# A change to a kernel

A Trainium2 kernel in raw Bass. Each change is traced through the code before it is run; then its result is given, and at the end why.

## The inputs

From the reference program:

~~~python
D_MODEL = 1024
BATCH = 1
SEQ = 512
DEPTH = 1
DEC_BATCH = 8
DEC_SEQ = 4
PAST_LEN = 4096
PAGE_SIZE = 128
D_MIX = D_MODEL
D_MLSTM = D_MIX // 2
MH = 4
DH = D_MLSTM // MH
D_S5 = D_MIX // 4
S5_CH = 16
S5_G = D_S5 // S5_CH
S5_P = 64
D_CONV = D_MIX - D_MLSTM - D_S5
CONV_W = 3
D_FF = ((8 * D_MODEL // 3 + 127) // 128) * 128
CHUNK = 64
EPS = 1e-6
SPLIT_SIZES = (D_MLSTM, D_MLSTM, D_MLSTM, D_MLSTM, MH, MH, D_S5, D_CONV, D_CONV, D_CONV)
PROJ_W = sum(SPLIT_SIZES)
kernel_name = "hymba_style_mlstm_s5_shortconv_macaron"
_drawn_inputs = setup_inputs
def setup_inputs(seed: int = 0) -> dict:
    key = jax.random.key(seed)
    ks = jax.random.split(key, 32)
    f32 = jnp.float32
    nrm = lambda k, shp, s: jax.random.normal(k, shp, f32) * s
    L = DEPTH
    a_im = jnp.broadcast_to(jnp.pi * jnp.arange(S5_P, dtype=f32), (L, S5_G, S5_P))
    fg_base = jnp.broadcast_to(jnp.linspace(3.0, 6.0, MH, dtype=f32), (L, MH))
    return {
        "x_prompt": nrm(ks[0], (BATCH, SEQ, D_MODEL), 1.0),
        "x_sample": nrm(ks[1], (DEC_BATCH, DEC_SEQ, D_MODEL), 1.0),
        "state_mlstm_C": nrm(ks[2], (L, DEC_BATCH, MH, DH, DH), 0.1),
        "state_mlstm_n": nrm(ks[3], (L, DEC_BATCH, MH, DH), 0.1),
        "state_mlstm_m": nrm(ks[4], (L, DEC_BATCH, MH), 0.5),
        "state_s5_re": nrm(ks[5], (L, DEC_BATCH, S5_G, S5_P), 0.5),
        "state_s5_im": nrm(ks[6], (L, DEC_BATCH, S5_G, S5_P), 0.5),
        "state_conv": nrm(ks[7], (L, DEC_BATCH, CONV_W - 1, D_CONV), 1.0),
        "ffn1_w1": nrm(ks[8], (L, D_MODEL, D_FF), D_MODEL ** -0.5),
        "ffn1_w3": nrm(ks[9], (L, D_MODEL, D_FF), D_MODEL ** -0.5),
        "ffn1_w2": nrm(ks[10], (L, D_FF, D_MODEL), D_FF ** -0.5),
        "ffn2_w1": nrm(ks[11], (L, D_MODEL, D_FF), D_MODEL ** -0.5),
        "ffn2_w3": nrm(ks[12], (L, D_MODEL, D_FF), D_MODEL ** -0.5),
        "ffn2_w2": nrm(ks[13], (L, D_FF, D_MODEL), D_FF ** -0.5),
        "norm_g": 1.0 + nrm(ks[14], (L, 6, D_MODEL), 0.02),
        "w_in": nrm(ks[15], (L, D_MODEL, PROJ_W), D_MODEL ** -0.5),
        "ig_bias": nrm(ks[16], (L, MH), 0.1),
        "fg_bias": fg_base + nrm(ks[17], (L, MH), 0.1),
        "s5_a_re": -0.5 + nrm(ks[18], (L, S5_G, S5_P), 0.01),
        "s5_a_im": a_im + nrm(ks[19], (L, S5_G, S5_P), 0.01),
        "s5_log_dt": jax.random.uniform(ks[20], (L, S5_G), f32, math.log(0.001), math.log(0.1)),
        "s5_b_re": nrm(ks[21], (L, S5_G, S5_P, S5_CH), (2 * S5_CH) ** -0.5),
        "s5_b_im": nrm(ks[22], (L, S5_G, S5_P, S5_CH), (2 * S5_CH) ** -0.5),
        "s5_c_re": nrm(ks[23], (L, S5_G, S5_CH, S5_P), (2 * S5_P) ** -0.5),
        "s5_c_im": nrm(ks[24], (L, S5_G, S5_CH, S5_P), (2 * S5_P) ** -0.5),
        "s5_d": nrm(ks[25], (L, D_S5), 1.0),
        "w_glu": nrm(ks[26], (L, D_S5, D_S5), D_S5 ** -0.5),
        "conv_w": nrm(ks[27], (L, CONV_W, D_CONV), CONV_W ** -0.5),
        "mix_g": 1.0 + nrm(ks[28], (L, D_MIX), 0.02),
        "w_out": nrm(ks[29], (L, D_MIX, D_MODEL), D_MIX ** -0.5),
    }
def setup_inputs(seed=0):
    import zlib
    import numpy as np
    out = dict(_drawn_inputs(seed))
    spreads = {}
    factors = {}
    for name, (base, spread) in spreads.items():
        noise = np.random.default_rng([zlib.crc32(name.encode()), seed]).standard_normal(out[name].shape)
        drawn = base * np.exp(spread * noise) if base else spread * noise
        out[name] = __import__('jax').numpy.asarray(drawn.astype(out[name].dtype))
    for name, factor in factors.items():
        out[name] = (out[name] * factor).astype(out[name].dtype)
    return out
~~~

## The kernel

This version passes the check below. Parts that the changes do not touch are left out, as marked.

~~~python
from contextlib import ExitStack
import numpy as np
import concourse.bass as bass
from concourse import mybir
F32 = mybir.dt.float32
F32R = mybir.dt.float32r
I32 = mybir.dt.int32
ALU = mybir.AluOpType
ACT = mybir.ActivationFunctionType
P = 128
D_MODEL, SEQ, DEC_BATCH, DEC_SEQ = 1024, 512, 8, 4
MH, DH, S5_G, S5_P, S5_CH, D_CONV, CONV_W = 4, 128, 16, 64, 16, 256, 3
D_FF = 2816
EPS = 1e-6
TS = DEC_BATCH * DEC_SEQ
T = SEQ + TS
HALF = T // 2
KD = D_MODEL // P
FT = D_FF // P
PARTS = (8, 8, 6)
assert sum(PARTS) == FT
UNIT = KD * P
NT = SEQ // P
NTT = NT + 1
LAST = T - P
SJ = S5_G * S5_P // P
CH = SEQ // 2
WBLK = [sum(SEQ - P * i for i in range(j)) for j in range(NT + 1)]
# ... lines 29 to 31 left out
M_GATE, M_U, M_Q, M_K, M_V, M_CG, M_HC, M_BG, M_O, M_END = 0, 1, 3, 7, 11, 15, 17, 19, 21, 25
FFN_UNITS = 2 * FT + KD * len(PARTS)
MIX_BASE = FFN_UNITS
OUT_BASE = MIX_BASE + M_END
FFN2_BASE = OUT_BASE + KD
PRM = {}
# ... lines 38 to 55 left out
def build(nc, A):
    with ExitStack() as ctx:
# ... lines 58 to 64 left out
        def sem(name):
            return ctx.enter_context(nc.semaphore(name))
        ps = ctx.enter_context(nc.psum_tensor("ps", [P, 8, 512], F32))
        psf = ps[:].rearrange("p b c -> p (b c)")
        x = sb("x", [P, KD, T])
        xh = sb("xh", [P, KD, T], F32R)
        xl = sb("xl", [P, KD, T], F32R)
# ... lines 72 to 74 left out
        act_t = sb("act_t", [P, 2, T])
        dve_t = sb("dve_t", [P, 2, T])
# ... lines 77 to 84 left out
        stat = sb("stat", [P, 64])
# ... lines 86 to 101 left out
        ut = mix("ut", 2, T)
# ... lines 103 to 110 left out
        cg = mix("cg", 2, T)
        zp = mix("zp", 2, SEQ + 2)
        zs = mix("zs", 2, DEC_BATCH, DEC_SEQ + 2)
        gl = mix("gl", 2, T)
        mbc_at = arena_at + 4 * used[0]
        mbc = mix("mbc", MH, T)
# ... lines 117 to 130 left out
        cst2 = sb("cst2", [P, NCST2], at=cg_at)
        sel, tpos = cst2[:, 0:MH * P], cst2[:, MH * P:]
# ... lines 133 to 138 stand in the diff
        vw = sb("vw", [P, 2, NT, P + 1], at=y_at + 4 * 3072)
        qs = sb("qs", [P, TS], at=y_at + 4 * 4104)
# ... lines 141 to 147 left out
        prm_ = {n: prm[:, a:b] for n, (a, b) in PRM.items()}
        cst_ = {n: cst[:, a:b] for n, (a, b) in CST.items()}
        ident, ones = cst_["ident"], cst_["ones"]
        norm_g = prm_["norm_g"].rearrange("p (n k) -> p n k", n=6)
# ... lines 152 to 154 left out
        h0 = prm_["h0"].rearrange("p (r j b) -> p r j b", r=2, j=SJ)
        conv0 = prm_["conv0"].rearrange("p (c b w) -> p c b w", c=2, w=2)
# ... lines 157 to 162 stand in the diff
            return t.rearrange("p (a c) -> p a c", a=2)
        def pair(b):
# ... lines 165 to 170 stand in the diff
        hi_done = sem("hi_done")
        split_done = sem("split_done")
        unit_used = sem("unit_used")
        xf_ready = sem("xf_ready")
        xh_ready = sem("xh_ready")
        xl_ready = sem("xl_ready")
        a_ready = sem("a_ready")
        bc_evac = sem("bc_evac")
# ... lines 179 to 185 left out
        xsq_ready = sem("xsq_ready")
        xsq_used = sem("xsq_used")
        xacc_ready = sem("xacc_ready")
        x_new = sem("x_new")
        stat_done = sem("stat_done")
        var_ready = sem("var_ready")
        std_ready = sem("std_ready")
        rcol_ready = sem("rcol_ready")
        bc_done = sem("bc_done")
# ... lines 195 to 197 left out
        x_in = [sem(f"x_in{i}") for i in range(4)]
# ... lines 199 to 205 left out
        e_sin = sem("e_sin")
# ... lines 207 to 212 stand in the diff
        bu_s = sem("bu_s")
        bus_evac = sem("bus_evac")
        hs_ready = sem("hs_ready")
        mb_done = sem("mb_done")
        mb_evac = sem("mb_evac")
# ... lines 218 to 227 left out
        glu_sig = sem("glu_sig")
        outb_ready = sem("outb_ready")
        conv_used = sem("conv_used")
        outc_ready = sem("outc_ready")
        nat_done = sem("nat_done")
        nat_evac = sem("nat_evac")
        d_ready = sem("d_ready")
        w_exp = sem("w_exp")
        w_ready = sem("w_ready")
        sc_done = sem("sc_done")
        p_ready = sem("p_ready")
# ... lines 239 to 252 left out
        def _(spe):
# ... lines 254 to 282 left out
            spe.dma_start(prm[:, gains.stop:], A["prm"][:, gains.stop:]).then_inc(prm_in, 16)
            spe.dma_start(cst2[:], A["cst2"]).then_inc(prm_in, 16)
            ffn(0, 0)
            for i in range(M_END):
# ... lines 287 to 293 stand in the diff
                    spe.wait_ge(prod_ready, SJ)
                    spe.dma_start(cs[:], A["cT"]).then_inc(cs_in, 16)
                    spe.wait_ge(s5_out, 1)
# ... lines 297 to 319 left out
        def _(act):
# ... lines 321 to 345 left out
            def ffn(f, u0, hb, yb, qb, before, inputs):
                prev = before
                for p, n in enumerate(PARTS):
# ... lines 349 to 365 left out
                        split(u0 + 3, (u0 + 1) % 2, half(3))
# ... lines 367 to 373 stand in the diff
                        for c in range(4):
# ... lines 375 to 397 left out
                    yb += KD
# ... lines 399 to 409 stand in the diff
                wait()
                if n >= 2:
                    act.wait_ge(xsq_used, n - 1)
                nc.scalar.activation(act_t[:, n % 2], src, ACT.Square).then_inc(xsq_ready, 1)
            def hi_part(kk):
                e = cnt["xs"]
                cnt["xs"] += 1
# ... lines 417 to 441 stand in the diff
                    act.wait_ge(split_done, 2)
                    sqrt_table()
                act.wait_ge(x_in[kk // 2], 16)
# ... lines 445 to 451 left out
# ... lines 452 to 503 stand in the diff
            def weights(h):
                act.wait_ge(d_ready, h + 1)
                nc.scalar.activation(wgt[:, h, 0:WBLK[NT]], wgt[:, h, 0:WBLK[NT]], ACT.Exp, scale=-1.0).then_inc(w_exp, 1)
                nc.scalar.activation(wgt[0:TS, h, WBLK[NT]:], wgt[0:TS, h, WBLK[NT]:], ACT.Exp, scale=-1.0).then_inc(w_exp, 1)
            def natural(h):
# ... lines 509 to 512 left out
                nc.scalar.copy(vn[:, h], ps[:, 5, :].rearrange("p (a d) -> p a d", a=NT)).then_inc(nat_evac, 1)
            for s in range(2, M_END + 2):
                if s < M_END:
                    mix_split(s)
# ... lines 517 to 524 stand in the diff
                        nc.scalar.copy(bus[:, :, g::4], ps[:, 4 + g, 0:4 * TS].rearrange("p (r j t) -> p r j t", r=2, t=TS))\
                            .then_inc(bus_evac, 1)
# ... lines 527 to 533 stand in the diff
                    nc.scalar.copy(sbc[:], sv[:, 1]).then_inc(mb_evac, 1)
                    nc.scalar.copy(cols[:, 0:52], ps[:, 5, 0:52]).then_inc(mb_evac, 1)
                    nc.scalar.copy(cols[0:TS, 52:60], ps[0:TS, 5, 52:60]).then_inc(mb_evac, 1)
# ... lines 537 to 546 left out
            for m in range(2):
                act.wait_ge(glu_done, m + 1)
                act.wait_ge(conv_used, 4)
                nc.scalar.activation(halves(act_t[:, m]), pair(6 if m == 0 else 4), ACT.Sigmoid).then_inc(glu_sig, 1)
# ... lines 551 to 566 stand in the diff
                    hi_part(3 + h)
                if h < MH:
                    square(mbc[:, h], lambda: act.wait_ge(hso_ready, h + 1))
# ... lines 570 to 586 left out
        def _(dve):
            V = nc.vector
            chain = [0]
            def link(ins):
                chain[0] += 1
                ins.then_inc(dve_chain, 1)
                dve.wait_ge(dve_chain, chain[0])
# ... lines 594 to 624 left out
            def ffn(f, u0, hb, yb, qb, before, inputs, between=lambda p, n: None):
                prev = before
                for p, n in enumerate(PARTS):
# ... lines 628 to 672 left out
                    prev = [lambda yb=yb, p=p, last=last, u1=u1: down_evac(6, 0, yb, qb, u1 + 6, p, last, 0),
                            lambda yb=yb, p=p, last=last, u1=u1: down_evac(7, 1, yb, qb, u1 + 7, p, last, 2)]
                    u0 = u1 + KD
# ... lines 676 to 688 stand in the diff
                V.tensor_tensor(xl[:, kk], dve_t[:, e % 2], xh[:, kk].bitcast(F32), ALU.subtract).then_inc(xl_ready, 1)
            def scaled(tiles):
                last = None
                for kk, write in tiles:
                    e = cnt["xs"]
                    cnt["xs"] += 1
                    if e >= 2:
                        dve.wait_ge(xh_ready, e - 1)
                        dve.wait_ge(xl_ready, e - 1)
                    write(dve_t[:, e % 2])
                    if last:
# ... lines 700 to 712 stand in the diff
                                       ALU.subtract).then_inc(xl_ready, 1)
                cnt["xs"] += 1
            def token_scale(bank, width, at):
                n = cnt["norm"]
                cnt["norm"] += 1
                dve.wait_ge(stat_done, n + 1)
# ... lines 719 to 725 stand in the diff
            def ffn_scale(bank):
                n = cnt["norm"]
                cnt["norm"] += 1
                dve.wait_ge(stat_done, n + 1)
# ... lines 730 to 737 stand in the diff
                scale()
                bc = psf[:, 4 * 512:4 * 512 + T]
                for kk in range(KD + 1):
                    if kk < KD:
                        note(V.tensor_tensor(y[:, kk], y[:, kk], bc, ALU.mult))
                        done = chain[0]
                    if kk:
                        dve.wait_ge(dve_chain, before)
                        V.scalar_tensor_tensor(x[:, kk - 1], y[:, kk - 1], gpost[:, g, kk - 1:kk], x[:, kk - 1],
                                               ALU.mult, ALU.add).then_inc(x_new, 1)
                    if kk > 1:
                        after_x(kk - 2)
                    before = done
                after_x(KD - 1)
# ... lines 752 to 813 left out
            lo_part(MIX_BASE, MIX_BASE % 2)
# ... lines 815 to 835 stand in the diff
                    step(V.tensor_tensor(row(R_G), row(R_G), row(R_B), ALU.subtract))
                    step(V.tensor_copy(row(R_GM), row(R_G)))
# ... lines 838 to 842 left out
                    step(V.tensor_tensor(bt(R_GM), bt(R_G), bt(R_M)[:, :, DEC_SEQ - 1:].to_broadcast([MH, DEC_BATCH, DEC_SEQ]),
                                         ALU.subtract))
# ... lines 845 to 850 stand in the diff
                e_im = ei[:, j].unsqueeze(1).to_broadcast([P, 2, CH])
                if j == 0:
                    dve.wait_ge(f_ready, 1)
                else:
                    dve.wait_ge(xrot_ready, 2 * j)
                two = lambda t: t.rearrange("p (a c) -> p a c", a=2)
                xr, xi = two(ps[:, 4, :]), two(ps[:, 5, :])
                for n, (a, b) in enumerate(((xr, e_re), (xi, e_im), (xi, e_re), (xr, e_im))):
                    V.tensor_tensor(two(rot[:, n]), a, b, ALU.mult).then_inc(rot_ready, 1)
            def s5_scan(j):
# ... lines 861 to 888 left out
            def exponents(h):
# ... lines 890 to 899 left out
# ... lines 900 to 906 stand in the diff
                note(V.tensor_tensor(zp[:, c, 2:], cg[:, c, 0:SEQ], act_t[:, c, 0:SEQ], ALU.mult))
# ... lines 908 to 919 left out
# ... lines 920 to 926 stand in the diff
                V.memset(stat[:, 54:55], 0.0).then_inc(outc_ready, 1)
# ... lines 928 to 940 stand in the diff
                if s == 22:
                    dve.wait_ge(ys_done, SJ)
# ... lines 943 to 954 left out
                if s in (M_BG + 2, M_BG + 3):
                    conv_out(s - M_BG - 2)
# ... lines 957 to 977 stand in the diff
# ... lines 978 to 983 left out
            def add_memory(h, half):
# ... lines 985 to 987 left out
                dst = cs[:, h, b0:b0 + 4]
                V.tensor_tensor(dst, ps[:, 7, :].rearrange("p (b d) -> p b d", b=4), dst, ALU.add).then_inc(cps_used, 1)
            sample_q(0)
            for h in range(MH + 1):
# ... lines 992 to 999 left out
                if h >= 1:
                    n = cnt["norm"]
                    cnt["norm"] += 1
                    dve.wait_ge(stat_done, n + 1)
                    link(V.tensor_tensor(stat[:, 0:NTT], ps[:, 6, 0:NTT], stat[:, 40:40 + NTT], ALU.mult))
                    V.tensor_scalar(stat[:, 0:NTT], stat[:, 0:NTT], 1.0 / DH, EPS, ALU.mult, ALU.add).then_inc(var_ready, 1)
                if h < MH:
# ... lines 1007 to 1018 stand in the diff
# ... lines 1019 to 1058 left out
            def link(ins):
                chain[0] += 1
                ins.then_inc(pool_chain, 1)
                pool.wait_ge(pool_chain, chain[0])
# ... lines 1063 to 1230 left out
        def _(pe):
            mm = nc.tensor.matmul
            cnt = {"norm": 0, "sq": 0, "post": 0, "bc": 0, "acc": 0}
            def unit(par, bank, n, a_hi, a_lo, wait_k=None):
                for kk in range(n):
                    if wait_k:
                        wait_k(kk)
                    for i, (w, a) in enumerate(((wh, a_hi), (wh, a_lo), (wl, a_hi))):
                        for s in range(2):
                            last = mm(ps[:, bank + s, 0:HALF], w[par][:, kk * P:(kk + 1) * P],
                                      a[:, kk, s * HALF:(s + 1) * HALF], start=(kk == 0 and i == 0),
                                      stop=(kk == n - 1 and i == 2))
                last.then_inc(unit_used, 1)
            def ffn(u0, hb, yb, e0):
# ... lines 1245 to 1249 left out
                for p, n in enumerate(PARTS):
                    if p == 0:
                        up(u0, hb, 0, lambda kk: pe.wait_ge(xl_ready, e0 + kk + 1))
# ... lines 1253 to 1259 stand in the diff
                    with pe.Fori(1 if p == 0 else 0, n // 2) as i:
# ... lines 1261 to 1270 left out
                                 (lambda kk: pe.wait_ge(h_lo, hb + kk + 1)) if c == 0 else None)
# ... lines 1272 to 1281 stand in the diff
                pe.wait_ge(xsq_ready, cnt["sq"] + 1)
                token_sums(act_t[:, cnt["sq"] % 2], bank, i == 0, i == n - 1).then_inc(xsq_used, 1)
                cnt["sq"] += 1
# ... lines 1285 to 1319 stand in the diff
                ins.then_inc(mb_done, 1)
            def gate_turn():
                pe.wait_ge(mb_evac, 1)
                for r, src in enumerate((R_M, R_F)):
                    for h in range(MH):
                        at = (r * MH + h) * TS
# ... lines 1326 to 1331 left out
                for a in range(NTT):
                    lo = P * a if a < NT else LAST
# ... lines 1334 to 1343 left out
            def bu(j):
                if j == 0:
                    pe.wait_ge(mb_evac, 5)
                else:
                    pe.wait_ge(rot_ready, 4 * j)
                a = slice(32 * (j % 4), 32 * (j % 4) + 32)
                for bank, mat in ((4, "re"), (5, "im")):
                    ins = mm(ps[:, bank, :], bbd[mat][a, j // 4, :], ut[a, j // 4, 0:SEQ], start=True, stop=True)
                ins.then_inc(bu_done, 1)
            def s5_y(j):
                pe.wait_ge(hst_ready, j + 1)
                a = slice(32 * (j % 4), 32 * (j % 4) + 32)
                for r in range(2):
                    ins = mm(ps[a, 6 + j // 4, :], cbd[:, r, j, :], hst[:, r], start=(r == 0), stop=(r == 1))
                ins.then_inc(ys_done, 1)
            def s5_y_sample():
                pe.wait_ge(hs_ready, 1)
                pe.wait_ge(rot_ready, 4 * SJ)
                for j in range(SJ):
                    a = slice(32 * (j % 4), 32 * (j % 4) + 32)
                    for r in range(2):
                        ins = mm(ps[a, 4, (j // 4) * TS:(j // 4 + 1) * TS], cbd[:, 2 + r, j, :], hs[:, r, j],
                                 start=(r == 0), stop=(r == 1))
                ins.then_inc(yss_done, 1)
            def turn(h):
# ... lines 1369 to 1372 left out
                    nc.tensor.transpose(ps[:, 4, a * P:(a + 1) * P], k[:, h, a * P:(a + 1) * P], ident)
# ... lines 1374 to 1390 stand in the diff
            for m in range(2):
# ... lines 1392 to 1394 left out
                bank = 6 if m == 0 else 4
                wg = prm_["w_glu"].rearrange("p (k c) -> p k c", k=2)
                for kk in range(2):
                    for s in range(2):
                        ins = mm(ps[:, bank + s, 0:HALF], wg[:, kk, m * P:(m + 1) * P], gl[:, kk, s * HALF:(s + 1) * HALF],
                                 start=(kk == 0), stop=(kk == 1))
                ins.then_inc(glu_done, 1)
            pe.wait_ge(glu_sig, 1)
            for h in range(MH):
                nc.tensor.transpose(ps[0:TS, 6, h * P:(h + 1) * P], k[:, h, SEQ:], ident)
# ... lines 1405 to 1429 stand in the diff
                        c = slice(b * DEC_SEQ, (b + 1) * DEC_SEQ)
                        ins = mm(ps[:, 5, c], cs[:, h, b], qs[:, c], start=(b == 0), stop=False, skip_group_check=True)
                    ins.then_inc(inter_done, 1)
                    pe.wait_ge(st_evac, h)
                    pe.wait_ge(vw_ready, h + 1)
# ... lines 1435 to 1448 stand in the diff
                    own = wgt[0:TS, h, WBLK[NT]:]
                    mm(ps[:, 5, 0:TS], sn[0:TS, 1, h], own[:, P - TS:], start=False, stop=True, skip_group_check=True)
                    for a in range(NT):
                        for jb in range(a + 1):
                            at = WBLK[jb] + P * (a - jb)
                            mm(ps[:, 5, TS + a:TS + a + 1], wgt[:, h, at:at + P], ones, start=False, stop=(jb == a),
                               skip_group_check=True)
# ... lines 1456 to 1463 stand in the diff
                        mm(ps[:, 7, 0:P + 1], kn[:, h, a], vw[:, h % 2, a], start=(a == 0), stop=(a == NT - 1))
                    mm(ps[:, 7, P + 8:P + 8 + DEC_BATCH], sn[0:TS, 0, h], wkm[0:TS, h], start=True, stop=True)\
                        .then_inc(st_done, 1)
            for m in range(KD):
# ... lines 1468 to 1477 stand in the diff
    return w.reshape(rows, P, cols, P).transpose(2, 1, 0, 3).reshape(cols, P, rows * P)
# ... lines 1479 to 1514 left out
    at = np.cumsum([0, dm, dm, dm, dm, MH, MH, 256, 256, 256, 256])
# ... lines 1516 to 1573 left out
~~~

## The check

Each version is built for the chip and then run in the instruction-level simulator with its race detector on. The run must end, and the outputs must be finite and agree with the reference within bounds. A version can fail by a data race, a semaphore race, a deadlock, NaN or inf, wrong values, a read of memory that it has not written, or a refusal by the build. The simulator fills memory that was never written with NaN and refuses most reads of bytes that still belong to an earlier tile.

## Change 1, to the kernel above

~~~diff
--- before.py
+++ after.py
@@ -133,6 +133,7 @@
         acc = sb("acc", [P, T], at=mbc_at)
         bcs = sb("bcs", [P, T], at=mbc_at + 4 * T)
         pst = sb("pst", [P, MH, P + 1], at=hs_at)
+        msc = dve_t[:, 0]
         rows = sb("rows", [P, 8, T], at=y_at)
         kn = sb("kn", [P, MH, NT, P], at=y_at)
         sn = sb("sn", [P, 2, MH, P], at=y_at + 4 * 2048)
@@ -157,6 +158,7 @@
         n0 = prm_["n0"].rearrange("p (h b) -> p h b", h=MH)
         m0 = prm_["m0"][0:MH, :]
         R_G, R_F, R_E, R_B, R_GM, R_M, R_KEEP, R_BND = range(8)
+        S5_STEP = (11, 12, 13, 14, 16, 17, 18, 19)
         R_IN = 24
         LRE, DT, THETA, MAG, FF, FHI, FLO, IDEN, AR, AI, FRE, FIM, S0, S1, S2, S3, S4, S5 = range(18)
         def halves(t):
@@ -165,6 +167,8 @@
             return ps[:, b:b + 2, 0:HALF]
         def row(r, a=0, b=T):
             return rows[0:MH, r, a:b]
+        def cols_of(at, norms=1):
+            return stat[:, at:at + 8 * norms].rearrange("p (n c) -> p n c", n=norms)[:, :, 0:NTT]
         def starts(ap):
             return ap[:, SEQ:T:DEC_SEQ]
         raw_full = [sem(f"raw_full{i}") for i in range(2)]
@@ -207,6 +211,7 @@
         e_ready = sem("e_ready")
         f_ready = sem("f_ready")
         t_evac = sem("t_evac")
+        o_ready = sem("o_ready")
         ga = sem("ga")
         gv = sem("gv")
         masks_ready = sem("masks_ready")
@@ -287,7 +292,7 @@
                 u = MIX_BASE + i
                 load(u, u % 2, A["win"][i])
                 if i == 9:
-                    spe.wait_ge(gv, 13)
+                    spe.wait_ge(gv, 14)
                     spe.dma_start(A["o_m"], row(R_E, SEQ - 1, T)).then_inc(m_out, 16)
                 if i == 22:
                     spe.wait_ge(hst_ready, SJ)
@@ -367,7 +372,7 @@
                     else:
                         root()
                         split(u0 + 3, (u0 + 1) % 2, half(3))
-                        scales_out()
+                        scales_out(bcs[:])
                         silu(hb, 0)
                     hidden_hi(hb, 0, 0)
                     with act.Fori(1, n // 2) as i:
@@ -399,11 +404,11 @@
                 return prev
             def sqrt_table():
                 nc.scalar.activation(stat[0:1, 62:63], stat[0:1, 62:63], ACT.Sqrt)
-            def root(w=NTT):
+            def root(norms=1):
                 n = cnt["norm"]
                 cnt["norm"] += 1
                 act.wait_ge(var_ready, n + 1)
-                nc.scalar.activation(stat[:, 8:8 + w], stat[:, 0:w], ACT.Sqrt).then_inc(std_ready, 1)
+                nc.scalar.activation(cols_of(16, norms), cols_of(0, norms), ACT.Sqrt).then_inc(std_ready, 1)
             def square(src, wait):
                 n = cnt["sq"]
                 cnt["sq"] += 1
@@ -417,25 +422,16 @@
                 cnt["xf"] += 1
                 act.wait_ge(xf_ready, cnt["xf"])
                 nc.scalar.copy(xh[:, kk], dve_t[:, e % 2]).then_inc(xh_ready, 1)
-            def pre_norm(n_x):
-                for kk in range(KD):
-                    if n_x is None:
-                        square(x[:, kk], lambda: act.wait_ge(x_in[kk // 2], 16))
-                    else:
-                        square(x[:, kk], lambda: act.wait_ge(x_new, n_x + kk + 1))
-                root()
-                for kk in range(KD):
-                    hi_part(kk)
             def inputs(g, ready):
                 for kk in range(KD):
                     ready(kk)
                     nc.scalar.activation(xh[:, kk], x[:, kk], ACT.Copy, scale=norm_g[:, g, kk:kk + 1]).then_inc(xh_ready, 1)
                     cnt["xs"] += 1
                     square(x[:, kk], lambda: None)
-            def scales_out():
+            def scales_out(dst):
                 cnt["bc"] += 1
                 act.wait_ge(bc_done, cnt["norm"])
-                nc.scalar.copy(bcs[:], psf[:, 6 * 512:6 * 512 + T]).then_inc(bc_evac, 1)
+                nc.scalar.copy(dst, psf[:, 6 * 512:6 * 512 + T]).then_inc(bc_evac, 1)
             def x_loaded(kk):
                 if kk == 0:
                     act.wait_ge(gain_in, 16)
@@ -452,52 +448,18 @@
             tail[1]()
             mix_split(1)
             root()
-            pre_norm(0)
-            def evac(i, dst, func=ACT.Copy, scale=1.0):
-                act.wait_ge(unit_used, MIX_BASE + i + 3)
-                b = 2 * (i % 2)
-                nc.scalar.activation(halves(dst), pair(b), func, scale=scale).then_inc(t_evac, 1)
-            def tile(i):
-                if i == M_GATE:
-                    act.wait_ge(unit_used, MIX_BASE + 3)
-                    act.wait_ge(x_new, KD)
-                    nc.scalar.activation(halves(row(R_G)), ps[0:MH, 0:2, 0:HALF], ACT.Identity,
-                                         bias=prm_["gate_b"][0:MH, 0:1]).then_inc(ga, 1)
-                    nc.scalar.copy(halves(row(R_F)), ps[32:32 + MH, 0:2, 0:HALF]).then_inc(ga, 1)
-                    act.wait_ge(ga, 2)
-                    nc.scalar.copy(stat[0:1, 63:64], stat[0:1, 0:1]).then_inc(t_evac, 1)
-                elif i < M_Q:
-                    evac(i, ut[:, i - M_U])
-                elif i < M_K:
-                    evac(i, q[:, i - M_Q])
-                elif i < M_V:
-                    evac(i, k[:, i - M_K], scale=DH ** -0.5)
-                elif i < M_CG:
-                    if i == M_V:
-                        act.wait_ge(hs_ready, 1)
-                    evac(i, v[:, i - M_V])
-                elif i < M_HC:
-                    evac(i, cg[:, i - M_CG])
-                elif i < M_O:
-                    n = i - M_HC
-                    if n >= 2:
-                        act.wait_ge(conv_used, n - 1)
-                    evac(i, act_t[:, n % 2])
-                else:
-                    h = i - M_O
-                    act.wait_ge(d_ready, MH)
-                    evac(i, mbc[:, h], ACT.Sigmoid)
+            inputs(2, lambda kk: act.wait_ge(x_new, kk + 1))
             def gates(s):
-                if s == 3:
-                    act.wait_ge(gv, 1)
-                    nc.scalar.activation(row(R_E), row(R_F), ACT.Abs).then_inc(ga, 1)
-                    act.wait_ge(ga, 3)
-                    nc.scalar.activation(row(R_E), row(R_E), ACT.Exp, scale=-1.0).then_inc(ga, 1)
                 if s == 4:
                     act.wait_ge(gv, 2)
+                    nc.scalar.activation(row(R_E), row(R_F), ACT.Abs).then_inc(ga, 1)
+                    act.wait_ge(ga, 1)
+                    nc.scalar.activation(row(R_E), row(R_E), ACT.Exp, scale=-1.0).then_inc(ga, 1)
+                if s == 5:
+                    act.wait_ge(gv, 3)
                     nc.scalar.activation(row(R_E), row(R_E), ACT.Ln).then_inc(ga, 1)
-                if s == 5:
-                    act.wait_ge(gv, 13)
+                if s == 6:
+                    act.wait_ge(gv, 14)
                     nc.scalar.activation(row(R_GM), row(R_GM), ACT.Exp).then_inc(ga, 1)
                     nc.scalar.activation(row(R_B), row(R_E), ACT.Exp, scale=-1.0).then_inc(ga, 1)
                     nc.scalar.activation(row(R_F, SEQ), row(R_F, SEQ), ACT.Exp).then_inc(ga, 1)
@@ -517,8 +479,14 @@
                 else:
                     u = OUT_BASE + s - M_END
                     split(u, u % 2, u // 2)
-                tile(s - 2)
+                if s == 2:
+                    root()
+                    scales_out(msc)
                 gates(s)
+                if s - 2 >= M_O:
+                    act.wait_ge(t_evac, s - 1)
+                    o_h = mbc[:, s - 2 - M_O]
+                    nc.scalar.activation(o_h, o_h, ACT.Sigmoid).then_inc(o_ready, 1)
                 if s == 6:
                     act.wait_ge(bu_s, 1)
                     for g in range(4):
@@ -527,7 +495,7 @@
                 if s == 8:
                     act.wait_ge(mb_done, 1)
                     nc.scalar.copy(mbc[:, :, 0:SEQ], ps[:, 4:8, :]).then_inc(mb_evac, 1)
-                if s == 10:
+                if s == 9:
                     act.wait_ge(mb_done, 2)
                     sv = ps[:, 4, 0:2 * MH * TS].rearrange("p (r h t) -> p r h t", r=2, h=MH)
                     nc.scalar.copy(mbc[:, :, SEQ:T], sv[:, 0]).then_inc(mb_evac, 1)
@@ -551,16 +519,14 @@
             act.wait_ge(nat_done, MH + 1)
             nc.scalar.copy(sn[0:TS, 0], ps[0:TS, 6, :].rearrange("p (h d) -> p h d", h=MH)).then_inc(nat_evac, 1)
             nc.scalar.copy(sn[0:TS, 1], ps[0:TS, 7, :].rearrange("p (h d) -> p h d", h=MH)).then_inc(nat_evac, 1)
-            for c in range(2):
-                square(cg[:, c], lambda: act.wait_ge(outb_ready, 2))
-            root()
-            for c in range(2):
-                hi_part(c)
-            for c in range(2):
-                square(gl[:, c], lambda: None)
-            root()
-            for c in range(2):
-                hi_part(2 + c)
+            act.wait_ge(outb_ready, 2)
+            act.wait_ge(outc_ready, 2)
+            for n, t in enumerate((cg, gl)):
+                for c in range(2):
+                    square(t[:, c], lambda: None)
+            root(2)
+            for kk in range(4):
+                hi_part(kk)
             for h in range(MH + 1):
                 if h >= 1:
                     root()
@@ -676,13 +642,14 @@
                     hb += n
                     yb += KD
                 return prev
-            def scale_col(bank, width):
+            def scale_col(bank, width, norms=1):
                 n = cnt["norm"]
                 cnt["norm"] += 1
                 dve.wait_ge(stat_done, n + 1)
-                V.tensor_scalar(stat[:, 0:NTT], ps[:, bank, 0:NTT], 1.0 / width, EPS, ALU.mult, ALU.add).then_inc(var_ready, 1)
+                sums = ps[:, bank, 0:8 * norms].rearrange("p (n c) -> p n c", n=norms)[:, :, 0:NTT]
+                V.tensor_scalar(cols_of(0, norms), sums, 1.0 / width, EPS, ALU.mult, ALU.add).then_inc(var_ready, 1)
                 dve.wait_ge(std_ready, n + 1)
-                V.reciprocal(stat[:, 16:16 + NTT], stat[:, 8:8 + NTT]).then_inc(rcol_ready, 1)
+                V.reciprocal(cols_of(16, norms), cols_of(16, norms)).then_inc(rcol_ready, 1)
                 dve.wait_ge(bc_done, n + 1)
             def lo_of(kk, e):
                 dve.wait_ge(xh_ready, e + 1)
@@ -700,13 +667,6 @@
                         lo_of(*last)
                     last = (kk, e)
                 lo_of(*last)
-            def pre_norm(g):
-                scale_col(3, D_MODEL)
-                bc = psf[:, 6 * 512:6 * 512 + T]
-                def write(kk):
-                    return lambda out: V.scalar_tensor_tensor(out, x[:, kk], norm_g[:, g, kk:kk + 1], bc, ALU.mult,
-                                                              ALU.mult).then_inc(xf_ready, 1)
-                scaled([(kk, write(kk)) for kk in range(KD)])
             def input_lo(g, kk):
                 dve.wait_ge(xh_ready, cnt["xs"] + 1)
                 V.scalar_tensor_tensor(xl[:, kk], x[:, kk], norm_g[:, g, kk:kk + 1], xh[:, kk].bitcast(F32), ALU.mult,
@@ -719,7 +679,7 @@
                 V.tensor_scalar(stat[:, 0:NTT], ps[:, bank, 0:NTT], 1.0 / width, EPS, ALU.mult, ALU.add).then_inc(var_ready, 1)
                 dve.wait_ge(std_ready, n + 1)
                 r_in = stat[:, at:at + NTT]
-                V.reciprocal(r_in, stat[:, 8:8 + NTT]).then_inc(rcol_ready, 1)
+                V.reciprocal(r_in, stat[:, 16:16 + NTT]).then_inc(rcol_ready, 1)
                 dve.wait_ge(rcol_ready, n + 1)
                 link(V.scalar_tensor_tensor(stat[:, at + 8:at + 8 + NTT], r_in, 1.0 / D_MODEL, r_in, ALU.mult, ALU.mult))
                 link(V.memset(acc[:], 0.0))
@@ -730,8 +690,8 @@
                 link(V.tensor_tensor(stat[:, 0:NTT], ps[:, bank, 0:NTT], stat[:, R_IN + 8:R_IN + 8 + NTT], ALU.mult))
                 V.tensor_scalar(stat[:, 0:NTT], stat[:, 0:NTT], 1.0, EPS, ALU.mult, ALU.add).then_inc(var_ready, 1)
                 dve.wait_ge(std_ready, n + 1)
-                link(V.reciprocal(stat[:, 8:8 + NTT], stat[:, 8:8 + NTT]))
-                V.tensor_tensor(stat[:, 16:16 + NTT], stat[:, 8:8 + NTT], stat[:, R_IN:R_IN + NTT], ALU.mult)\
+                link(V.reciprocal(stat[:, 16:16 + NTT], stat[:, 16:16 + NTT]))
+                V.tensor_tensor(stat[:, 16:16 + NTT], stat[:, 16:16 + NTT], stat[:, R_IN:R_IN + NTT], ALU.mult)\
                     .then_inc(rcol_ready, 1)
                 dve.wait_ge(bc_done, n + 1)
             def post_norm(g, scale, after_x=lambda kk: None):
@@ -815,21 +775,20 @@
             tail[0]()
             tail[1]()
             lo_part(MIX_BASE + 1, (MIX_BASE + 1) % 2)
-            post_norm(0, lambda: ffn_scale(6))
-            pre_norm(2)
+            post_norm(0, lambda: ffn_scale(6), lambda kk: input_lo(2, kk))
             def gate(s):
                 def step(ins):
                     gate.n += 1
                     ins.then_inc(gv, 1)
                     dve.wait_ge(gv, gate.n)
-                if s == 2:
+                if s == 3:
+                    step(V.tensor_scalar(row(R_G), row(R_G), prm_["gate_b"][0:MH, 0:1], None, ALU.add))
+                    step(V.tensor_scalar(row(R_F), row(R_F), prm_["gate_b"][0:MH, 1:2], None, ALU.add))
+                if s == 4:
                     dve.wait_ge(ga, 2)
-                    step(V.tensor_scalar(row(R_F), row(R_F), prm_["gate_b"][0:MH, 1:2], None, ALU.add))
-                if s == 3:
-                    dve.wait_ge(ga, 4)
                     step(V.tensor_scalar(row(R_E), row(R_E), 1.0, None, ALU.add))
-                if s == 4:
-                    dve.wait_ge(ga, 5)
+                if s == 5:
+                    dve.wait_ge(ga, 3)
                     dve.wait_ge(masks_ready, 4)
                     step(V.scalar_tensor_tensor(row(R_F), row(R_F), 0.0, row(R_E), ALU.min, ALU.subtract))
                     step(V.tensor_tensor_scan(row(R_B), row(R_KEEP), row(R_F), 0.0, ALU.mult, ALU.add))
@@ -845,6 +804,35 @@
                     step(V.tensor_tensor(row(R_E), row(R_B), row(R_M), ALU.add))
                     step(V.tensor_tensor(bt(R_F), m0.unsqueeze(2).to_broadcast([MH, DEC_BATCH, DEC_SEQ]), bt(R_M), ALU.subtract))
             gate.n = 0
+            def evac(i):
+                dve.wait_ge(unit_used, MIX_BASE + i + 3)
+                def take(dst, factor=1.0):
+                    b = 4 if i == 2 else 2 * (i % 2)
+                    V.scalar_tensor_tensor(halves(dst), pair(b), factor, halves(msc), ALU.mult, ALU.mult).then_inc(t_evac, 1)
+                if i == M_GATE:
+                    dve.wait_ge(bc_evac, cnt["bc"])
+                    for a, r in ((0, R_G), (32, R_F)):
+                        link(V.tensor_tensor(halves(row(r)), ps[a:a + MH, 0:2, 0:HALF], halves(msc[a:a + MH]), ALU.mult))
+                    V.memset(stat[:, 53:54], 0.0).then_inc(t_evac, 1)
+                elif i < M_Q:
+                    take(ut[:, i - M_U])
+                elif i < M_K:
+                    take(q[:, i - M_Q])
+                elif i < M_V:
+                    take(k[:, i - M_K], DH ** -0.5)
+                elif i < M_CG:
+                    if i == M_V:
+                        dve.wait_ge(hs_ready, 1)
+                    take(v[:, i - M_V])
+                elif i < M_HC:
+                    if i == M_CG:
+                        dve.wait_ge(mb_evac, 5)
+                    take(cg[:, i - M_CG])
+                elif i < M_O:
+                    take(act_t[:, (i - M_HC) % 2])
+                else:
+                    take(mbc[:, i - M_O])
+                dve.wait_ge(t_evac, i + 1)
             def s5_in(j):
                 dve.wait_ge(bu_done, j + 1)
                 e_re = er[:, j].unsqueeze(1).to_broadcast([P, 2, CH])
@@ -900,7 +888,6 @@
                 settle()
                 V.memset(stat[:, 52:53], 0.0).then_inc(d_ready, 1)
             def conv_in(c):
-                dve.wait_ge(t_evac, M_HC + c + 1)
                 if c == 0:
                     note(V.memset(zp[:, :, 0:2], 0.0))
                     note(V.tensor_copy(zs[:, :, :, 0:2], conv0))
@@ -920,7 +907,6 @@
                 settle()
                 V.memset(stat[:, 53:54], 0.0).then_inc(conv_used, 1)
             def conv_out(c):
-                dve.wait_ge(t_evac, M_BG + c + 1)
                 note(V.tensor_tensor(cg[:, c], cg[:, c], act_t[:, c], ALU.mult))
                 settle()
                 V.memset(stat[:, 53:54], 0.0).then_inc(conv_used, 1)
@@ -928,13 +914,18 @@
             for s in range(2, M_END + 2):
                 u = MIX_BASE + s
                 lo_part(u, u % 2)
+                if s == 2:
+                    token_scale(7, D_MODEL, 16)
+                    cnt["bc"] += 1
+                if s == 3:
+                    evac(0)
+                if s >= 3:
+                    evac(s - 2)
                 gate(s)
-                if 12 <= s <= 19:
-                    if s > 12:
-                        s5_scan(s - 13)
-                    s5_in(s - 12)
-                if s == 20:
-                    s5_scan(SJ - 1)
+                if s - 1 in S5_STEP:
+                    s5_scan(S5_STEP.index(s - 1))
+                if s in S5_STEP:
+                    s5_in(S5_STEP.index(s))
                 if s == 21:
                     exponents(0)
                     exponents(1)
@@ -957,21 +948,23 @@
             for m in range(2):
                 dve.wait_ge(glu_sig, 2)
                 V.tensor_tensor(gl[:, m], gl[:, m], act_t[:, m], ALU.mult).then_inc(outb_ready, 1)
-            def cat_tile(src, kk, bank, g):
+            def cat_tile(src, kk, bank, g, sample_at=8):
                 def write(out):
                     V.scalar_tensor_tensor(out[:, 0:SEQ], src[:, 0:SEQ], g, ps[:, bank, :], ALU.mult, ALU.mult).then_inc(dve_chain, 1)
                     chain[0] += 1
-                    V.scalar_tensor_tensor(out[:, SEQ:T], src[:, SEQ:T], g, ps[:, 6, 8:8 + TS], ALU.mult, ALU.mult)\
+                    V.scalar_tensor_tensor(out[:, SEQ:T], src[:, SEQ:T], g, ps[:, 6, sample_at:sample_at + TS], ALU.mult, ALU.mult)\
                      .then_inc(dve_chain, 1)
                     chain[0] += 1
                     settle()
                     V.memset(stat[:, 55:56], 0.0).then_inc(xf_ready, 1)
                 return (kk, write)
             mix_g = prm_["mix_g"]
-            scale_col(6, D_CONV)
-            scaled([cat_tile(cg[:, c], c, 3, mix_g[:, c:c + 1]) for c in range(2)])
-            scale_col(6, D_CONV)
-            scaled([cat_tile(gl[:, c], 2 + c, 3, mix_g[:, 2 + c:3 + c]) for c in range(2)])
+            for n in range(2):
+                dve.wait_ge(xsq_ready, 2 * KD + 2 * n + 2)
+                V.tensor_tensor(dve_t[:, n], act_t[:, 0], act_t[:, 1], ALU.add).then_inc(xsq_used, 2)
+            scale_col(6, D_CONV, 2)
+            scaled([cat_tile(cg[:, c], c, 3, mix_g[:, c:c + 1], 32) for c in range(2)] +
+                   [cat_tile(gl[:, c], 2 + c, 4, mix_g[:, 2 + c:3 + c], 64) for c in range(2)])
             def sample_q(h):
                 if h == 0:
                     link(V.memset(prodn[:], 0.0))
@@ -1007,12 +1000,13 @@
                     add_memory(h, 0)
                 if h >= 1:
                     dve.wait_ge(std_ready, n + 1)
-                    link(V.reciprocal(stat[:, 8:8 + NTT], stat[:, 8:8 + NTT]))
-                    V.tensor_tensor(stat[:, 16:16 + NTT], stat[:, 8:8 + NTT], stat[:, 32:32 + NTT], ALU.mult)\
+                    link(V.reciprocal(stat[:, 16:16 + NTT], stat[:, 16:16 + NTT]))
+                    V.tensor_tensor(stat[:, 16:16 + NTT], stat[:, 16:16 + NTT], stat[:, 32:32 + NTT], ALU.mult)\
                      .then_inc(rcol_ready, 1)
                 if h < MH:
                     add_memory(h, 1)
                     dve.wait_ge(num_done, h + 1)
+                    dve.wait_ge(o_ready, h + 1)
                     note(V.tensor_tensor(mbc[:, h, 0:SEQ], ps[:, 3 + h % 2, :], mbc[:, h, 0:SEQ], ALU.mult))
                     note(V.tensor_tensor(mbc[:, h, SEQ:], ps[:, 5, 0:TS], mbc[:, h, SEQ:], ALU.mult))
                     note(V.tensor_copy(stat[:, 24:24 + NTT], ps[:, 5, TS:TS + NTT]))
@@ -1253,7 +1247,7 @@
                         up(u0, hb, 1)
                         input_sums(7)
                         up(u0, hb, 2)
-                        spread(R_IN, 6, 7, 0)
+                        spread(R_IN, 6, 7, 0).then_inc(bc_done, 1)
                         cnt["bc"] += 1
                         pe.wait_ge(bc_evac, cnt["bc"])
                         up(u0, hb, 3)
@@ -1272,10 +1266,10 @@
                     u0 += KD
                     hb += n
                     yb += KD
-            def token_sums(src, bank, first, last):
+            def token_sums(src, bank, first, last, at=0):
                 for c in range(NTT):
                     lo = P * c if c < NT else LAST
-                    ins = mm(ps[:, bank, c:c + 1], src[:, lo:lo + P], ones, start=(first and c == 0), stop=last,
+                    ins = mm(ps[:, bank, at + c:at + c + 1], src[:, lo:lo + P], ones, start=(first and c == 0), stop=last,
                              skip_group_check=True)
                 return ins
             def squares(i, n, bank):
@@ -1285,35 +1279,31 @@
                 if i == n - 1:
                     mm(ps[:, bank, NTT:NTT + 1], ident, ones, start=False, stop=True, skip_group_check=True)\
                         .then_inc(stat_done, 1)
-            def spread(col, bank, bank_s, col_s):
-                n = cnt["norm"]
-                cnt["norm"] += 1
-                pe.wait_ge(rcol_ready, n + 1)
+            def spread(col, bank, bank_s, col_s, more=False):
+                if not more:
+                    cnt["norm"] += 1
+                    pe.wait_ge(rcol_ready, cnt["norm"])
                 for c in range(NTT):
                     w = P if c < NT else TS
                     out = ps[:, bank, P * c:P * c + P] if c < NT else ps[:, bank_s, col_s:col_s + TS]
                     ins = mm(out, stat[:, col + c:col + 1 + c].to_broadcast([P, P]), ident[:, P - w:P], start=True, stop=True)
-                ins.then_inc(bc_done, 1)
+                return ins
             def input_sums(bank):
                 cnt["acc"] += 1
                 pe.wait_ge(xacc_ready, cnt["acc"])
                 token_sums(acc, bank, True, True).then_inc(stat_done, 1)
                 cnt["sq"] += KD
-            def pre_norm():
-                input_sums(3)
-                spread(16, 6, 7, 0)
             def post_norm():
                 cnt["post"] += KD
                 pe.wait_ge(ysq_used, cnt["post"] + 2)
                 token_sums(acc, 6, True, True).then_inc(stat_done, 1)
-                spread(16, 4, 5, 0)
+                spread(16, 4, 5, 0).then_inc(bc_done, 1)
             pe.wait_ge(cst_in, 16)
             ffn(0, 0, 0, 0)
             post_norm()
-            pre_norm()
             def gate_spread():
-                pe.wait_ge(gv, 13)
-                pe.wait_ge(ga, 8)
+                pe.wait_ge(gv, 14)
+                pe.wait_ge(ga, 6)
                 pe.wait_ge(bus_evac, 4)
                 for h in range(MH):
                     ins = mm(ps[:, 4 + h, :], sel[0:MH, h * P:(h + 1) * P], row(R_M, 0, SEQ), start=True, stop=True)
@@ -1374,17 +1364,21 @@
                 for a in range(NT):
                     ins = nc.tensor.transpose(ps[:, 5, a * P:(a + 1) * P], v[:, h, a * P:(a + 1) * P], ident)
                 ins.then_inc(nat_done, 1)
-            after = {4: [sample_bu], 6: [gate_spread], 8: [gate_turn], 21: [lambda: s5_y_sample()],
+            after = {4: [sample_bu], 6: [gate_spread], 7: [gate_turn], 21: [lambda: s5_y_sample()],
                      22: [lambda: turn(0)], 23: [lambda: turn(1)], 24: [lambda: turn(2)]}
             for j in range(SJ):
-                after.setdefault(10 + j, []).append(lambda j=j: bu(j))
-                after.setdefault(13 + j, []).append(lambda j=j: s5_y(j))
+                after.setdefault(S5_STEP[j] - 2, []).append(lambda j=j: bu(j))
+                after.setdefault(S5_STEP[j] + 1, []).append(lambda j=j: s5_y(j))
             for i in range(M_END):
                 u = MIX_BASE + i
                 pe.wait_ge(split_done, u + 3)
-                if i >= 2:
+                if i > 2:
                     pe.wait_ge(t_evac, i - 1)
-                unit(u % 2, 2 * (i % 2), KD, xh, xl, (lambda kk: pe.wait_ge(xl_ready, KD + kk + 1)) if i == 0 else None)
+                if i == 2:
+                    input_sums(7)
+                    unit(u % 2, 4, KD, xh, xl, lambda kk: spread(16, 6, 7, 0).then_inc(bc_done, 1) if kk == 3 else None)
+                else:
+                    unit(u % 2, 2 * (i % 2), KD, xh, xl, (lambda kk: pe.wait_ge(xl_ready, KD + kk + 1)) if i == 0 else None)
                 for f in after.get(i, ()):
                     f()
             pe.wait_ge(gelu_ready, 1)
@@ -1405,25 +1399,27 @@
             for h in range(MH):
                 ins = nc.tensor.transpose(ps[0:TS, 7, h * P:(h + 1) * P], v[:, h, SEQ:], ident)
             ins.then_inc(nat_done, 1)
+            def scores(h):
+                if h:
+                    pe.wait_ge(p_ready, h)
+                for jb in range(NT):
+                    at = (0, 512, 1024, 1280)[jb]
+                    mm(psf[:, at:at + SEQ - P * jb], k[:, h, P * jb:P * jb + P], q[:, h, P * jb:SEQ], start=True, stop=True)
+                mm(ps[0:TS, 1, 384:512], k[:, h, SEQ:], q[:, h, LAST:T], start=True, stop=True).then_inc(sc_done, 1)
+            pe.wait_ge(t_evac, M_END)
+            scores(0)
+            pe.wait_ge(glu_sig, 2)
             pe.wait_ge(nat_evac, 2 * MH + 2)
-            for c in range(2):
-                squares(c, 2, 6)
-            spread(16, 3, 6, 8)
-            pe.wait_ge(xf_ready, KD + 2)
-            for c in range(2):
-                squares(c, 2, 6)
-            spread(16, 3, 6, 8)
-            pe.wait_ge(t_evac, M_END)
-            pe.wait_ge(glu_sig, 2)
+            for n in range(2):
+                cnt["sq"] += 2
+                pe.wait_ge(xsq_used, cnt["sq"])
+                ins = token_sums(dve_t[:, n], 6, n == 0, True, 8 * n)
+            ins.then_inc(stat_done, 1)
+            spread(16, 3, 6, 32)
+            spread(24, 4, 6, 64, more=True).then_inc(bc_done, 1)
             pe.wait_ge(cs_in, 16)
             for h in range(MH + 1):
                 if h < MH:
-                    if h:
-                        pe.wait_ge(p_ready, h)
-                    for jb in range(NT):
-                        at = (0, 512, 1024, 1280)[jb]
-                        mm(psf[:, at:at + SEQ - P * jb], k[:, h, P * jb:P * jb + P], q[:, h, P * jb:SEQ], start=True, stop=True)
-                    mm(ps[0:TS, 1, 384:512], k[:, h, SEQ:], q[:, h, LAST:T], start=True, stop=True).then_inc(sc_done, 1)
                     pe.wait_ge(hso_ready, h)
                     pe.wait_ge(qs_ready, h + 1)
                     for b in range(DEC_BATCH):
@@ -1435,14 +1431,14 @@
                     mm(ps[:, 7, :], sn[0:TS, 0, h], vbig[0:TS, 0:4].rearrange("p b d -> p (b d)"), start=True, stop=True)\
                         .then_inc(cps_done, 1)
                 if h:
-                    pe.wait_ge(xf_ready, KD + 4 + h - 1)
+                    pe.wait_ge(xf_ready, 4 + h - 1)
                     squares(0, 1, 6)
                 if h < MH:
                     pe.wait_ge(cps_used, 2 * h + 1)
                     mm(ps[:, 7, :], sn[0:TS, 0, h], vbig[0:TS, 4:8].rearrange("p b d -> p (b d)"), start=True, stop=True)\
                         .then_inc(cps_done, 1)
                     pe.wait_ge(p_ready, h + 1)
-                    pe.wait_ge(xf_ready, KD + 4 + max(h - 1, 0))
+                    pe.wait_ge(xf_ready, 4 + max(h - 1, 0))
                     for jb in range(NT):
                         mm(ps[:, 3 + h % 2, P * jb:], vn[:, h, jb], wgt[:, h, WBLK[jb]:WBLK[jb + 1]], start=(jb == 0),
                            stop=(jb == NT - 1), skip_group_check=True)
@@ -1456,8 +1452,10 @@
                     mm(ps[:, 5, TS + NT:TS + NTT], own, ones[0:TS], start=False, stop=False, skip_group_check=True)
                     mm(ps[:, 5, TS + NT:TS + NTT], prodn[:], ones, start=False, stop=True, skip_group_check=True)\
                         .then_inc(num_done, 1)
+                    if h < MH - 1:
+                        scores(h + 1)
                 if h:
-                    spread(16, 3 + (h - 1) % 2, 6, 8)
+                    spread(16, 3 + (h - 1) % 2, 6, 8).then_inc(bc_done, 1)
                 if h < MH:
                     pe.wait_ge(cps_used, 2 * h + 2)
                     for a in range(NT):
@@ -1468,10 +1466,11 @@
                 u = OUT_BASE + m
                 pe.wait_ge(split_done, u + 3)
                 if m == 0:
-                    pe.wait_ge(xf_ready, 2 * KD)
+                    pe.wait_ge(xf_ready, KD)
                 pe.wait_ge(y_evac, 24 + m + 1)
                 unit(u % 2, 2 * (m % 2), KD, xh, xl, (lambda kk: pe.wait_ge(xl_ready, 2 * KD + kk + 1)) if m == 0 else None)
             post_norm()
+            cnt["bc"] += 1
             ffn(FFN2_BASE, FT, 32, 3 * KD)
             post_norm()
 def _tiles(w, rows, cols):
~~~

### Trace

1. Hunks in order.
 - `msc = dve_t[:, 0]`, `S5_STEP`, `cols_of` and semaphore `o_ready` are new. The m_out wait becomes gv 14.
 - ACT: `scales_out(dst)`; `root(norms)` writes stat 16.. instead of 8..; `pre_norm` becomes `inputs(2, ...)`; `evac`/`tile` are gone; `gates` move a step later with new ga/gv counts; sigmoid runs in place on `mbc`; the mb evacuation moves from s 10 to 9; the concat squares are merged under `root(2)`.
 - DVE: `scale_col(norms)`; `input_lo` runs in post_norm; `token_scale(7, D_MODEL, 16)` at s 2; `evac(i)`; S5 follows `S5_STEP`; two adds go into `dve_t`; `cat_tile` gains a sample column; `o_ready` wait.
 - PE: `spread` returns its instruction; sums at bank 7; unit 2 goes to banks 4 and 5; gate_turn moves to 7; `scores(h)` is hoisted; xf_ready counts fall by KD; `cnt["bc"] += 1` comes before ffn2.

2. Mix inputs. ACT waits x_new kk+1, writes `xh[:, kk]` and squares x. `input_lo` waits `xh_ready, cnt["xs"] + 1`. Is x read on DVE right after a DVE write to it? That wait follows ACT's x_new wait for the same kk, so the write has completed. xl_ready reaches 16; unit 0 waits KD+kk+1 = 9..16, and the output projection waits 2*KD+kk+1 = 17.. as before. Counts agree.

3. Does step 2 of the mix deadlock? PE i=2 waits split_done, then `input_sums(7)` waits xacc_ready and gives stat_done. DVE s=2 runs lo_part (unit 0 is used) and token_scale: var_ready, ACT root, std_ready, reciprocal, rcol_ready. PE at kk == 3 spreads and gives bc_done. ACT, with cnt norm 3, waits bc_done 3 (ffn input 1, post 2, mix 3). It writes `msc` and gives bc_evac 2. Nothing in this chain needs unit 2 to finish first.

4. PSUM banks around it. Unit 2 writes banks 4 and 5, last read by post_norm's `bc`. All xl of the mix come after those reads, and unit 0 waited for them. The spread writes bank 6 and bank 7 columns 0:32, after DVE has read the bank 7 sums. sample_bu at i=4 writes banks 4..7 after `t_evac, 3`. evac(2) gives that 3 by reading `pair(4)`, and evac(0) waited for bc_evac before it. For i=3, t_evac 2 frees banks 2 and 3. For i=24, t_evac 23 means evac(22) is done, which freed banks 0 and 1. i=2 has no t_evac wait and needs none, since no earlier mix unit wrote its banks and unit 0 waited for the `bc` reads.

5. evac operands. The gate case takes `ps[a:a + MH, 0:2, 0:HALF]` and `msc[a:a + MH]`, a = 0 and 32, with output on partitions 0..3. That is one PSUM and one SBUF tensor input, both starting at partition a, which is legal for VectorE. Each result passes `link`, then a memset increments t_evac. The other cases increment it on the multiply and then wait i+1.

6. Gates. DVE s 3 gives gv 1, 2. ACT s 4 waits 2 and gives ga 1, 2; DVE s 4 waits ga 2 and gives gv 3. ACT s 5 waits 3 and gives ga 3; DVE s 5 waits ga 3. The old total of 13 was 2 + 11; the new one is 3 + 11 = 14. ACT s 6 gives three, ga 6, which is PE's number. The DMA's gv 14 matches.

7. mb. After i=6 gate_spread needs bus_evac 4 from ACT s=6, which needs only unit 4. After i=7 gate_turn waits mb_evac 1 from ACT s=8, whose split needs unit 6. ACT s=9 waits mb_done 2 and reaches mb_evac 5. bu(0) comes after i=9 and waits 5. No cycle. `cg` lies over `cst2`; the first cg evacuation waits mb_evac 5, after PE's reads of `sel`.

8. S5. s5_in runs at 11,12,13,14,16,17,18,19 and scans one step later, at 12..15 and 17..20. bu(j) runs after i = 9..12, 14..17, and s5_y after 12..15, 17..20. bu(1) after i=10 waits rot_ready 4 from DVE s=11, which needs unit 9 only. bu(4) after 14 waits 16, from s=14. s5_y(0) after i=12 needs scan(0) at s=12. The last is s5_y(7) at 20 with scan(7) at s=20. Offsets equal the old ones.
   The DVE wait `hs_ready, 1` at evac(11), s=13, is a new place for it. Its producer is in left-out lines.

9. Buffers formerly guarded on ACT. `act_t` for i=17..20 is written by DVE, and its conv readers are on DVE behind settle. The dropped conv_in and conv_out waits are replaced by evac's own `dve.wait_ge(t_evac, i + 1)`; conv_out(0) at s=21 follows evac(19). `mbc[:, h]` is written at s=23+h, while exponents(0) and (1) ran at s=21; the calls for 2 and 3 are not printed. ACT's sigmoid waits t_evac s-1 = 22 at s=23, exactly evac(21). DVE's reader waits o_ready h+1.

10. `msc` must live from s=2 to s=26. Does another write to `dve_t[:, 0]` fall between? The printed writers are `scaled`, which runs after the loop, and the two adds, also after it. Lines 908 to 919, 861 to 888 and 943 to 954 are left out, so a scratch use there cannot be judged.

11. Stat columns. ACT now writes stat[16:21] directly. Could PE's earlier `spread(16, ...)` still read them? DVE waits `bc_done, n + 1` in scale_col and ffn_scale before the next var_ready. After the mix token_scale, which has no such wait, the first evac waits bc_evac, itself behind bc_done. In-place reciprocals read after std_ready and wait through link or rcol_ready.

12. Concat. ACT squares are n = 16..19, waiting xsq_used 15..18. Pool's input consumption supplied 16; DVE's first add waits xsq_ready 18 and raises it to 18, its second waits 20 and raises it to 20. PE, at cnt sq 16, waits 18 then 20. The next squares waits xsq_ready 21. `act_t[:, 0]` is rewritten by n=18 only after xsq_used 17, so after the first add.

13. Bank 6. The start flag is set only at n 0, c 0. By the Trainium skill's PSUM page it clears the bank's written bits, so columns 1..4 and 8..12 overwrite. `sums` reads 0:5 and 8:13. The spreads use stat 16.. and 24.., columns 32:64 and 64:96, and banks 3 and 4. Bank 4's GLU result was released by glu_sig 2. `cat_tile` reads columns 32 and 64, matching. Head 0's numerators in bank 3 and head 1's in bank 4 follow xf_ready 4.

14. `scores(0)` writes banks 0..2 after t_evac 25, all units evacuated. `scores(h + 1)` waits p_ready h+1, already met in that iteration. Output unit 0 waits xf_ready 8, i.e. 4 + 4, matching the removed KD. Norm counters step once per engine for the merged norm, since `more=True` skips PE's. PE's bc: 1, +1, +1 = 3 at ffn2; ACT gives 1, 2, 3.

15. Arithmetic. The per-token scale is factored out of the product and applied once in each evacuation; the gate bias comes after it, and k keeps its factor. The values agree with the former order up to rounding.

16. Weighing. No printed line gives a cycle, a stale read or a wrong count. The riskiest new access is the long-lived `msc` in `dve_t[:, 0]`; its fill is closed by `dve.wait_ge(bc_evac, cnt["bc"])`, its lifetime only as far as the printed writers show. The moved hs_ready wait is second. The version is expected to pass.

Verdict before the run: it passes the check (chance of passing: 80 in 100).

### Result

The version passed the check.

## Why change 1 passed

A near version deadlocked:

~~~text
DeadlockException: Deadlock detected!
simulate(): machine quiescent with 59 timeline(s) still parked — deadlock:
  core 0 I-1228: parked on SemWait { wait: SyncWait { sync_type: semaphore, id: 118, ant_name: Some("xsq_used"), wait_mode: sem_ge_imm, wait_value: Some(17), wait_reg: None }, receive_overhead_ns: 8 }
  core 0 I-2894: parked on SemWait { wait: SyncWait { sync_type: semaphore, id: 117, ant_name: Some("xsq_ready"), wait_mode: sem_ge_imm, wait_value: Some(26), wait_reg: None }, receive_overhead_ns: 11 }
[cut]
~~~

From that version to this one:

~~~diff
--- before.py
+++ after.py
@@ -961,5 +961,5 @@
             mix_g = prm_["mix_g"]
             for n in range(2):
-                dve.wait_ge(xsq_ready, 3 * KD + 2 * n + 2)
+                dve.wait_ge(xsq_ready, 2 * KD + 2 * n + 2)
                 V.tensor_tensor(dve_t[:, n], act_t[:, 0], act_t[:, 1], ALU.add).then_inc(xsq_used, 2)
             scale_col(6, D_CONV, 2)
~~~

The place most easily broken is the turn where DVE sums two squared tiles out of the two-slot `act_t`. `square` number n waits `xsq_used, n - 1` before it reuses a slot. Two norms now take their squares with `inputs`, 8 each, so the concat squares are numbers 16 to 19. After the first pair `xsq_ready` stands at 18. The line `dve.wait_ge(xsq_ready, 2 * KD + 2 * n + 2)` waits 18 and then 20. The first add raises `xsq_used` from 16 to 18, which frees squares 18 and 19, and the second raises it to 20. PE waits the same 18 and 20.

The near version had `3 * KD`, so its first wait was 26. Its message shows I-2894 parked on `xsq_ready` 26 and I-1228 on `xsq_used` 17. These are likely DVE's first add and ACT's square number 18. ACT needs the add, the add needs 8 squares more than ACT can have issued, and neither moves.

The rule comes from the code: with two slots, a consumer's threshold cannot exceed what the producer may issue before that consumer runs. The message agrees. That a first wait of 18 lets the kernel finish is shown by this version's pass. The simulator's pass settles nothing about the chip.

The trace in hindsight. The forecast was right, and step 12 decided it: squares 16 to 19, waits of 18 and 20, `xsq_used` rising 16, 18, 20.

Step 4 is false in "All xl of the mix come after those reads": `input_lo(2, 0)` is issued at kk = 2, before the `bc` reads for kk = 3 to 7. Only the last three, for tiles 5 to 7, are issued after all eight; unit 0 waits up to `xl_ready` 16, so its conclusion stands.

The starting value 16 of `xsq_used` in step 12 rested on left-out Pool lines. Steps 8, 9 and 10 left the `hs_ready` producer, `exponents` 2 and 3, and scratch use of `dve_t[:, 0]` open. The clean run settles these as far as the check reaches.

To carry over. When a change reroutes which norms feed a shared two-slot buffer and its counting semaphores, recount the producer's total at each consumer, and check that the consumer's threshold can be reached before the producer needs that consumer's own increment.
